# A change to a kernel

A Trainium2 kernel in raw Bass. Each change is traced through the code before it is run; then its result is given, and at the end why.

## The inputs

From the reference program:

~~~python
D_MODEL = 1024
BATCH = 1
SEQ = 512
DEPTH = 1
GRID_W = 64
CTX_LEN = 256
DN_HEADS = 4
DN_DK = 128
DN_DV = 128
DN_QK = DN_HEADS * DN_DK
DN_WIDTH = DN_HEADS * DN_DV
DN_CONV_DIM = 2 * DN_QK + DN_WIDTH
SHORT_CONV = 7
CHUNK = 64
CF_CH = 512
CF_K = 31
D_MIX = DN_WIDTH + CF_CH
OFF_Z = DN_CONV_DIM
OFF_BA = OFF_Z + DN_WIDTH
OFF_CF = OFF_BA + 4 * DN_HEADS
D_IN = OFF_CF + 2 * CF_CH
N_EXPERTS = 64
TOP_K = 6
N_GROUPS = 8
TOPK_GROUPS = 4
D_EXPERT = 256
D_SHARED = 256
ROUTED_SCALE = 2.5
MOE_BLOCK = 128
EPS = 1e-6
DEPTH_2 = 2
N_MIXERS = 2
N_RWKV = (DEPTH_2 + N_MIXERS - 1) // N_MIXERS
N_MLA = DEPTH_2 // N_MIXERS
NORM_EPS = 1e-6
RWKV_HEAD = 64
RWKV_HEADS = D_MODEL // RWKV_HEAD
DECAY_LORA = 64
ICLR_LORA = 64
GN_EPS = 64e-5
N_DIR = 2
MLA_HEADS = 16
QK_NOPE = 64
QK_ROPE = 32
V_HEAD = 64
Q_LORA = 384
KV_LORA = 256
MLA_GATE = MLA_HEADS * V_HEAD
MLA_IN = Q_LORA + KV_LORA + QK_ROPE + MLA_GATE
ROPE_THETA = 10000.0
Q_BLOCK = 128
_drawn_inputs = setup_inputs
def setup_inputs(seed=0):
    out = dict(first_inputs(seed))
    for name, value in second_inputs(seed + 1).items():
        if name != "x":
            out[name + "_2"] = value
    return out
def setup_inputs(seed=0):
    import zlib
    import numpy as np
    out = dict(_drawn_inputs(seed))
    spreads = {}
    factors = {'ctx': 3.147,
     'c_ctx': 4.871,
     'g_mix': 3.051,
     'dn_norm_g': 3.258,
     'cf_ln_g': 3.809,
     'cf_ln_b': 4.56,
     'g_final': 2.72,
     'norm_g_2': 3.564,
     'rwkv_w1_2': 8.0,
     'rwkv_w2_2': 8.0,
     'rwkv_a0_2': 8.0,
     'rwkv_k_k_2': 3.235,
     'rwkv_k_a_2': 3.672,
     'rwkv_lnx_g_2': 7.849,
     'rwkv_lnx_b_2': 8.0,
     'mla_q_norm_g_2': 8.0,
     'mla_w_qb_2': 3.534,
     'mla_kv_norm_g_2': 8.0}
    for name, (base, spread) in spreads.items():
        noise = np.random.default_rng([zlib.crc32(name.encode()), seed]).standard_normal(out[name].shape)
        drawn = base * np.exp(spread * noise) if base else spread * noise
        out[name] = jnp.asarray(drawn.astype(out[name].dtype))
    for name, factor in factors.items():
        out[name] = (out[name] * factor).astype(out[name].dtype)
    return out
~~~

## The kernel

This version passes the check below. Parts that the changes do not touch are left out, as marked.

~~~python
from contextlib import ExitStack, contextmanager
import concourse.bass as bass
from concourse import mybir
F32 = mybir.dt.float32
ALU = mybir.AluOpType
ACT = mybir.ActivationFunctionType
AX = mybir.AxisListType
P = 128
D = 1024
KD = D // P
TC, TX = 256, 512
NT = (TC + TX) // P
# ... lines 13 to 29 left out
HD = 64
# ... lines 31 to 61 left out
    def wait(self, back=0):
# ... lines 63 to 73 left out
RC = 32
FA_, FR_, FB_, FK_ = range(4)
# ... lines 76 to 80 left out
def constants():
# ... lines 82 to 99 left out
    out[:, MIX_COL + 4:SLOT_COL] = (s_ // HD == t_ // HD)
# ... lines 101 to 103 left out
    for d in range(2):
        at = PAIR_COL + d * (LANE_COL - PAIR_COL) // 2
        out[:, at:at + 2 * HD + RC] = 1
        out[:, at + HD:at + HD + RC] = (u < s) if d == 0 else (u > s)
        at += 2 * HD + RC
        out[:, at:at + RC + HD] = 1
# ... lines 110 to 125 left out
    half = 16
# ... lines 127 to 130 left out
    for at in (0, 64):
# ... lines 132 to 135 left out
    at, where = 0, {}
# ... lines 137 to 148 left out
def load_parameters(K, I):
# ... lines 150 to 166 left out
    with ExitStack() as c, phase(nc, "consts_in rows_in turned cols_done x_in eps_set") as (block, S):
# ... lines 168 to 171 left out
        def _(sp):
# ... lines 173 to 175 left out
            for where, rows, dst in ((WHERE_A, rows_a, ra), (WHERE_B, rows_b, rb)):
                for name, src in rows.items():
                    sp.dma_start(dst[where[name]:where[name] + src.shape[0], :], src).then_inc(S["rows_in"], 16)
# ... lines 179 to 202 left out
def modulation(K, vectors, w, b, N, row, rows_needed=None):
# ... lines 204 to 243 left out
def spread(K, row, columns, broadcasts):
    nc = K.nc
    with ExitStack() as c, phase(nc, "sel_a sel_set turned cols_done spread_done copied") as (block, S):
# ... lines 247 to 271 left out
        def _(dve):
            dve.wait_ge(S["turned"], 1)
            for n, (_, gain, dst) in enumerate(columns):
                src = K.bank[0][:, n * KD * 2:(n + 1) * KD * 2].rearrange("p (k r) -> p k r", r=2)
                if gain is None:
                    dve.tensor_copy(dst, src).then_inc(S["cols_done"], 1)
                else:
                    for r in range(2):
                        dve.scalar_tensor_tensor(out=dst[:, :, r], in0=src[:, :, r], scalar=1.0, in1=gain,
# ... lines 281 to 299 left out
        N = len(tiles)
# ... lines 301 to 350 left out
def mixer_inputs(K, I, C, zT, cfa, cfs, ba):
# ... lines 352 to 358 left out
    NU = 3
    with ExitStack() as c, phase(nc, names) as (block, S):
        w_in = (S["w_in0"], S["w_in1"], S["w_in2"])
        U = c.enter_context(sbuf(nc, "conv_in", [P, NU, UC + UX], F32))
# ... lines 363 to 436 left out
        def _(dve):
            dve.wait_ge(S["pads"], 4)
            tap_done = (S["tap_c"], S["tap_x"])
            for f in range(NQKV):
                dve.wait_ge(S["qkv_out"], f + 1)
                for tap in range(TAPS):
                    col = WHERE_B["dn_conv_w"] + tap * NQKV + f
                    wt = K.colB[:, col:col + 1]
                    for seg, (u0, c0, n, done) in enumerate(((0, 0, TC, S["conv_c"]), (UC, TC, TX, S["conv_x"]))):
                        src, dst = U[:, f % NU, u0 + tap:u0 + tap + n], C[:, f, c0:c0 + n]
                        if tap == 0:
                            ins = dve.tensor_scalar(dst, src, wt, None, ALU.mult)
                        else:
                            dve.wait_ge(tap_done[seg], f * (TAPS - 1) + tap)
                            ins = dve.scalar_tensor_tensor(out=dst, in0=src, scalar=wt, in1=dst,
# ... lines 452 to 457 left out
    N = 2 * H1
# ... lines 459 to 501 left out
def turn_back(K, sources, destinations):
    nc = K.nc
    with phase(nc, "turned_a turned_b out_a out_b") as (block, S):
        @block.tensor
        def _(pe):
            for n, src in enumerate(sources):
                for lo, hi, b, turned, out in ((0, 4, 0, S["turned_a"], S["out_a"]), (4, NT, 1, S["turned_b"], S["out_b"])):
                    if n >= 2:
                        pe.wait_ge(out, n - 1)
                    for j in range(lo, hi):
                        tr = pe.transpose(K.bank[2 * (n % 2) + b][:, (j - lo) * P:(j - lo + 1) * P],
                                          src[:, j * P:(j + 1) * P], K.ident)
# ... lines 514 to 587 left out
def delta_gates(K, I, ba, G):
    nc = K.nc
    with ExitStack() as c, phase(nc, "par_in a_step d_step sums gl_out") as (block, S):
        def buf(name):
            return c.enter_context(sbuf(nc, name, [P, 2, NT, H1], F32))
# ... lines 593 to 595 left out
        W = NT * H1
        @block.sync
        def _(sp):
            for n, src in enumerate((I["dn_a_log"], I["dn_dt_bias"])):
                sp.dma_start(par[:, n, :, :], src[0].partition_broadcast(P)).then_inc(S["par_in"], 16)
            sp.wait_ge(S["par_in"], 32)
        @block.vector
        def _(dve):
# ... lines 604 to 617 left out
            for d in range(2):
                step(dve.tensor_copy(G["cumg"][:, d, :, :], K.bank[0][:, d * W:(d + 1) * W]
                                     .rearrange("p (j h) -> p j h", h=H1)))
            step(dve.tensor_copy(gl[:, :, :, :], K.bank[1][:, 0:2 * W]
# ... lines 622 to 641 left out
        def _(pe):
            pe.wait_ge(S["d_step"], 6)
            for d in range(2):
                gd = g[:, d, :, :].rearrange("p j h -> p (j h)")
                pe.matmul(K.bank[0][:, d * W:(d + 1) * W], K.inc[d], gd, start=True, stop=True)
                mm = pe.matmul(K.bank[1][:, d * W:(d + 1) * W], K.ones, gd, start=True, stop=True)
# ... lines 648 to 651 left out
        def buf(name):
            return c.enter_context(sbuf(K.nc, f"inv_{name}{d}", [P, 4, P], F32))
# ... lines 654 to 710 left out
def delta_step(K, C, Ktok, Vtok, G, O, St, tile_of, with_output):
    nc = K.nc
    names = "st_f st_b mm_f mm_b v_f v_b a_f a_b p_f p_b"
    with ExitStack() as c, phase(nc, names) as (block, S):
        def buf(name, d):
            return c.enter_context(sbuf(nc, f"{name}{d}", [P, 4, P], F32))
# ... lines 717 to 732 left out
        def _(pool):
            for d in dirs:
                j = tile_of[d]
                step = Chain(pool, ps[d])
                for q, src in ((GC, G["cumg"]), (BETA, G["beta"]), (EGC, G["egc"]), (EKD, G["ekd"]), (EGL, G["egl"])):
                    step.put(pool.tensor_copy(gcj[d][:, q, :], src[:, d, bass.ds(j, 1), :]
# ... lines 739 to 914 left out
    N = len(tiles)
# ... lines 916 to 965 left out
        buf = lambda name, shape: c.enter_context(sbuf(nc, "rt_" + name, shape, F32))
# ... lines 967 to 1024 left out
    N = len(weights)
# ... lines 1026 to 1116 left out
def forget(pool, sems):
    for sem in sems:
# ... lines 1119 to 1125 left out
        buf = lambda name, shape, dt=F32: c.enter_context(sbuf(nc, "dp_" + name, shape, dt))
# ... lines 1127 to 1246 left out
def slots_start(K, Wb, Hg, h_rows, idx, cols, tile, weights):
    with phase(K.nc, "in0 in1 zeroed copied got0 got1") as (block, S):
# ... lines 1249 to 1255 left out
        def _(dve):
            dve.memset(Hg[:, :, :], 0.0).then_inc(S["zeroed"], 1)
        @block.tensor
        def _(pe):
            pe.wait_ge(S["zeroed"], 1)
        @block.scalar
        def _(act):
            act.wait_ge(S["zeroed"], 1)
        @block.gpsimd
        def _(pool):
            pool.tensor_copy(cols[:, 0:2], idx[:, bass.ds(tile, 2)]).then_inc(S["copied"], 1)
            pool.wait_ge(S["copied"], 1)
            pool.wait_ge(S["zeroed"], 1)
# ... lines 1269 to 1442 left out
def mixture(K, I, scratch):
# ... lines 1444 to 1446 left out
    src = lambda e: tuple(a[0][bass.ds(e, 1)].rearrange("o k n -> (o k) n")
                          for a in (I["exp_w_gate"], I["exp_w_up"], I["exp_w_down"]))
    shared = (I["sh_w_gate"][0], I["sh_w_up"][0], I["sh_w_down"][0])
    with ExitStack() as c:
# ... lines 1451 to 1457 left out
        with ExitStack() as c2:
# ... lines 1459 to 1464 left out
            owner = lambda u: src(nc.values_load(extra[0:1, bass.ds(u + 1, 1)], engines=(mybir.EngineType.SP,),
                                                 min_val=0, max_val=NE - 1))
            in_use = nc.values_load(extra[0:1, 0:1], min_val=0, max_val=FURTHER)
            slots_start(K, Wb, Hg, h_rows, idx, cols, 0, (src(0), src(1)))
            with nc.Fori(0, NE // AT_ONCE - 1) as n:
                e = n * AT_ONCE
                step(e, [src(e + t) for t in range(2, AT_ONCE)], [src(e + AT_ONCE), src(e + AT_ONCE + 1)], True)
            step(NE - AT_ONCE, [src(n) for n in range(NE - AT_ONCE + 2, NE)], [owner(0), owner(1)], True)
# ... lines 1473 to 1477 left out
        with phase(nc, "zeroed") as (block, S):
            @block.vector
            def _(dve):
                dve.memset(acc[:, :, :], 0.0).then_inc(S["zeroed"], 1)
# ... lines 1482 to 1577 left out
def rwkv_prepare(K, I, rw, tw, ta):
    nc = K.nc
    with ExitStack() as c0:
# ... lines 1581 to 1596 left out
        two = (0, 1)
# ... lines 1598 to 1601 left out
        heads = lambda t: t.rearrange("p (h n) -> p h n", n=HD)
        wide = lambda ap: ap.unsqueeze(2).broadcast_to([P, H2, HD])
        names = " ".join(f"{n}{s}" for n in ("in_k", "in_rv", "lowered", "mm", "v", "a", "p", "stored") for s in two)
        with nc.Fori(0, NT // 2) as pair:
            with phase(nc, names) as (block, S):
# ... lines 1607 to 1678 left out
                def _(dve):
# ... lines 1680 to 1686 left out
                    for s in two:
                        step = steps[s]
                        step.put(dve.memset(st[s][:, 3, :], 0.0))
                        for a, (dst, base) in enumerate(((lw[s], w0), (aa[s], a0))):
                            dve.wait_ge(mm[s], a + 1)
                            for d in range(2):
                                for half in range(2):
                                    part = slice(half * 512, (half + 1) * 512)
# ... lines 1695 to 1716 left out
def rwkv_features(K, I, rw, fm, lane_in, lane_out, Dg):
    nc = K.nc
    CH, CT = P // RC, KD
    names = ("lw_in0 lw_in1 raw_in0 raw_in1 masks_in f_mm exp_done turned scaled decay_out l_mm l_out fm_st0 fm_st1 "
             "l_st0 l_st1 lane_ld lane_st entered lane_step lane_done diag_set")
    with ExitStack() as c, phase(nc, names) as (block, S):
        buf = lambda name, shape: c.enter_context(sbuf(nc, "rf_" + name, shape, F32))
        IN = buf("in", [P, 2, 5, D])
        E = buf("exps", [P, 2, 2, CT, CH, RC + 1])
        F = buf("features", [P, 2, 4, CT, CH, RC])
# ... lines 1727 to 1733 left out
        N = len(units)
        ORDER = ((FA_, 1), (FB_, 3), (FK_, 2), (FR_, 0))
        own = lambda d: slice(d == 0, RC + (d == 0))
        before = lambda d: slice(d == 1, RC + (d == 1))
        @block.sync
        def _(sp):
            def load(n):
                i, d, j = units[n]
                s, rows = n % 2, slice(j * P, (j + 1) * P)
# ... lines 1743 to 1747 left out
            def store(n):
                s = n % 2
                for m, (a, _) in enumerate(ORDER):
                    sp.wait_ge(S["scaled"], 8 * n + 2 * m + 2)
                    sp.dma_start(fm[n, a], F[:, s, a, :, :, :].rearrange("p k c t -> p (k c t)")).then_inc(fm_st[s], 16)
# ... lines 1753 to 1768 left out
            sp.dma_start(mx[:, :, :], I["consts"][:, FUTURE_COL:FUTURE_COL + 2 * CH * (RC + 1)]
                         .rearrange("p (d n) -> p d n", d=2)).then_inc(S["masks_in"], 16)
            sp.dma_start(lm[:, :, :], I["consts"][:, LANE_COL:LANE_COL + RC * RC].rearrange("p (s t) -> p s t", t=RC))\
                .then_inc(S["masks_in"], 16)
# ... lines 1773 to 1787 left out
        def _(pe):
            def future(n):
# ... lines 1790 to 1794 left out
                for k in range(CT):
                    W = CH * (RC + 1)
                    m = pe.matmul(K.bank[k // 3][:, (k % 3) * W:(k % 3 + 1) * W], IN[:, s, 4, k * P:(k + 1) * P],
# ... lines 1798 to 1812 left out
            def cross(n):
# ... lines 1814 to 1816 left out
                for k in range(CT):
                    for ch in range(CH):
                        for q in range(2):
                            r = slice(q * HD, (q + 1) * HD)
                            m = pe.matmul(K.bank[6 + q][ch * RC:(ch + 1) * RC, k * RC:(k + 1) * RC],
                                          F[r, s, FB_, k, ch, :], F[r, s, FA_, k, ch, :], start=True, stop=True)
                m.then_inc(S["l_mm"], 1)
            pe.wait_ge(S["masks_in"], 32)
# ... lines 1825 to 1831 left out
        def _(act):
            def exps(n):
                s = n % 2
                if n >= 2:
                    act.wait_ge(S["scaled"], 8 * (n - 1))
                    act.wait_ge(S["decay_out"], n - 1)
                for b, (k0, k1) in enumerate(((0, 3), (3, 6), (6, 8))):
                    act.wait_ge(S["f_mm"], 3 * n + b + 1)
                    src = K.bank[b][:, 0:(k1 - k0) * CH * (RC + 1)].rearrange("p (k c t) -> p k c t", c=CH, t=RC + 1)
                    act.activation(E[:, s, 0, k0:k1, :, :], src, ACT.Exp, scale=-1.0).then_inc(S["exp_done"], 1)
                    act.activation(E[:, s, 1, k0:k1, :, :], src, ACT.Exp).then_inc(S["exp_done"], 1)
            def cross_out(n):
                s = n % 2
                act.wait_ge(S["l_mm"], n + 1)
                if n >= 2:
                    act.wait_ge(l_st[s], 16 * CH * (n // 2))
                for q in range(2):
                    act.activation(LC[:, s, q::2, :], K.bank[6 + q][:, 0:CT * RC].rearrange("p (k t) -> p k t", t=RC),
                                   ACT.Copy).then_inc(S["l_out"], 1)
            exps(0)
            for n in range(N):
                if n + 1 < N:
                    exps(n + 1)
                cross_out(n)
        @block.gpsimd
        def _(pool):
            for n, (i, d, j) in enumerate(units):
                pool.wait_ge(S["exp_done"], 6 * (n + 1))
                at = 0 if d == 0 else RC
                pool.tensor_copy(Dg[:, d, :, j * CH:(j + 1) * CH].unsqueeze(3), E[:, n % 2, 1, :, :, at:at + 1])\
                    .then_inc(S["decay_out"], 1)
        @block.vector
        def _(dve):
            step = Chain(dve, S["lane_step"])
            def scale(n):
                i, d, j = units[n]
                s = n % 2
                dve.wait_ge(S["exp_done"], 6 * (n + 1))
                if n >= 2:
                    dve.wait_ge(fm_st[s], 16 * 4 * (n // 2))
                    dve.wait_ge(S["l_mm"], n - 1)
                for m, (a, _) in enumerate(ORDER):
                    e = E[:, s, 0 if a in (FA_, FR_) else 1, :, :, before(d) if a == FA_ else own(d)]
                    for half in range(2):
                        u = 8 * n + 2 * m + half
                        dve.wait_ge(S["turned"], u + 1)
                        hs = slice(4 * half, 4 * half + 4)
                        src = K.bank[3 + u % 3][:, :].rearrange("p (k c t) -> p k c t", c=CH, t=RC)
                        if a == FA_:
                            ins = dve.scalar_tensor_tensor(out=F[:, s, a, hs, :, :], in0=src, scalar=-1.0,
                                                           in1=e[:, hs], op0=ALU.mult, op1=ALU.mult)
                        else:
                            ins = dve.tensor_tensor(F[:, s, a, hs, :, :], src, e[:, hs], ALU.mult)
                        ins.then_inc(S["scaled"], 1)
            def lanes(i):
                h = P // 2
                dve.wait_ge(S["lane_ld"], 16 * (i + 1))
                if i:
                    dve.wait_ge(S["lane_done"], 2 * i)
                dve.tensor_tensor(wk[0:h, :, :], lin[0:h, :, :], lm[0:h, :, :], ALU.mult).then_inc(S["entered"], 1)
                dve.tensor_tensor(wk[h:P, :, :], lin[h:P, :, :].rearrange("p s t -> p t s"), lm[h:P, :, :], ALU.mult)\
                    .then_inc(S["entered"], 1)
                dve.wait_ge(S["entered"], 2 * i + 2)
                for k in range(1, RC - 1):
                    n = RC - 1 - k
                    part = pr[:, 0:k * n].rearrange("p (s t) -> p s t", t=n)
                    step(dve.tensor_tensor(part, wk[:, 0:k, k:k + 1].broadcast_to([P, k, n]),
                                           wk[:, k:k + 1, k + 1:RC].broadcast_to([P, k, n]), ALU.mult))
                    step(dve.tensor_tensor(wk[:, 0:k, k + 1:RC], wk[:, 0:k, k + 1:RC], part, ALU.add))
                dve.memset(wk[:, :, :].rearrange("p s t -> p (s t)")[:, 0::RC + 1], 1.0).then_inc(S["diag_set"], 1)
                dve.wait_ge(S["diag_set"], i + 1)
                if i:
                    dve.wait_ge(S["lane_st"], 16 * i)
                dve.tensor_copy(lo[0:h, :, :], wk[0:h, :, :]).then_inc(S["lane_done"], 1)
                dve.tensor_copy(lo[h:P, :, :], wk[h:P, :, :].rearrange("p s t -> p t s")).then_inc(S["lane_done"], 1)
            for i in range(NT):
                scale(2 * i)
                scale(2 * i + 1)
                if i:
                    lanes(i - 1)
            lanes(NT - 1)
def rwkv_scan(K, I, rw, Y, fm, lane_out, Dg):
# ... lines 1914 to 1925 stand in the diff
        RV = buf("right", [P, 2, CH, H2, HD])
        AM, W1 = buf("am", [P, H2, P]), buf("w", [P, 2, H2, P])
# ... lines 1928 to 1935 stand in the diff
        E_, O_ = slice(0, HD), slice(HD, P)
        vside = (slice(HD, HD + RC), slice(RC, HD))
        sside = (slice(HD + RC, P), slice(0, RC))
        SCB, AB, WB, SAB, SB, YB = (0, 1), (2, 3), 4, 5, 6, 7
        @block.sync
        def _(sp):
            def load(u, half):
                i, d, j = units[u]
                g = 8 * u + 4 * half
                ks, hs = slice(4 * half, 4 * half + 4), slice(8 * half, 8 * half + 8)
                if u:
# ... lines 1947 to 1956 stand in the diff
                    rs = slice(ch * RC, (ch + 1) * RC)
                    sp.dma_start(TB[rs, hs, rs], lane_out[u].rearrange("(h c) (s t) -> c s h t", c=CH, t=RC)[ch][:, hs])\
                        .then_inc(t_in[half], 16)
# ... lines 1960 to 1968 stand in the diff
                            sp.dma_start(RV[vside[p], u % 2, ch, p::2, :], v[:, p::2, :]).then_inc(v_in[u % 2], 16)
            sp.dma_start(mk[:, :, :], I["consts"][:, PAIR_COL:LANE_COL].rearrange("p (d n) -> p d n", d=2))\
                .then_inc(S["masks_in"], 16)
            sp.wait_ge(S["preset"], 8)
            sp.wait_ge(S["zeroed"], 4)
            for u in range(N):
                load(u, 0)
                load(u, 1)
        @block.gpsimd
        def _(pool):
            pool.memset(TB[:, :, :], 0.0).then_inc(S["zeroed"], 1)
# ... lines 1980 to 1991 stand in the diff
                if k % 4 == 0:
                    inputs(u, k // 4)
                if u == 0 and k == 0:
                    pe.wait_ge(S["preset"], 8)
                pe.wait_ge(S["sc_out"], 2 * g)
                for ch in range(CH):
                    for sides, lhs in ((sside, (BT[E_, k, ch, :], BT[O_, k, ch, :])),
                                       (vside, (KI[E_, k, ch, HD:W], KI[O_, k, ch, 0:RC]))):
                        for p, part in enumerate((E_, O_)):
                            m = pe.matmul(K.bank[SCB[p]][sides[p], ch * P:ch * P + W], lhs[p], RI[part, k, ch, :],
                                          start=True, stop=True)
                m.then_inc(S["sc_mm"], 1)
                pe.wait_ge(S["a_out"], 2 * g)
                for ch in range(CH):
                    for p, part in enumerate((E_, O_)):
                        m = pe.matmul(K.bank[AB[p]][ch * RC:(ch + 1) * RC, 0:W], AT[part, k, ch, :], KI[part, k, ch, :],
                                      start=True, stop=True)
                m.then_inc(S["a_mm"], 1)
            def carry(u, k):
                g = 8 * u + k
                pe.wait_ge(S["a_out"], 2 * g + 2)
                pe.wait_ge(S["w_out"], g)
                for p in range(2):
                    h = 2 * k + p
                    m = pe.matmul(K.bank[WB][:, p * P:(p + 1) * P], AM[:, h, :], TB[:, h, :], start=True, stop=True)
                m.then_inc(S["w_mm"], 1)
            def solve(u, q):
                n, ch = CH * u + q, chunk(u, q)
                if q == 0:
                    pe.wait_ge(S["w_out"], 8 * (u + 1))
                    pe.wait_ge(v_in[u % 2], 16 * 2 * CH * (u // 2 + 1))
                if q or u >= 2:
                    pe.wait_ge(S["s_out"], 2 * n if q else 2 * CH * (u - 1))
                pe.wait_ge(S["sa_out"], 2 * n)
                for k in range(CT):
                    for p in range(2):
                        h = 2 * k + p
                        m = pe.matmul(K.bank[SAB][sside[p], k * HD:(k + 1) * HD], W1[:, u % 2, h, ch * RC:(ch + 1) * RC],
                                      RV[:, u % 2, ch, h, :], start=True, stop=True)
                m.then_inc(S["sa_mm"], 1)
            def state(u, q):
# ... lines 2033 to 2039 stand in the diff
                    for p, part in enumerate((E_, O_)):
                        h = 2 * k + p
                        m = pe.matmul(K.bank[SB][part, k * HD:(k + 1) * HD], LS[u % 2][:, p, k, ch, RC:W],
                                      RV[:, u % 2, ch, h, :], start=True, stop=True)
                m.then_inc(S["s_mm"], 1)
            def output(u, q):
                n, ch = CH * u + q, chunk(u, q)
                if q % 2 == 0:
                    pe.wait_ge(S["y_out"], n // 2)
                for k in range(CT // 2):
                    for p in range(2):
                        for hg in range(2):
                            h = 8 * hg + 2 * k + p
                            at = (2 * (q % 2) + hg) * RC
                            m = pe.matmul(K.bank[YB][at:at + RC, (2 * k + p) * HD:(2 * k + p + 1) * HD],
                                          LS[u % 2][:, p, 4 * hg + k, ch, 0:RC], RV[:, u % 2, ch, h, :], start=True, stop=True)
                m.then_inc(S["y_mm"], 1)
            def slot(u):
                for q in range(CH):
                    if u >= 0:
                        solve(u, q)
                    if u + 1 < N:
                        prepare(u + 1, 2 * q)
                        if q:
                            carry(u + 1, 2 * q - 1)
                    if u >= 0:
                        state(u, q)
                        if q < CH - 1:
                            output(u, q)
                    if u + 1 < N:
                        prepare(u + 1, 2 * q + 1)
                        carry(u + 1, 2 * q)
                    if u >= 0 and q == CH - 1:
                        output(u, q)
                if u + 1 < N:
                    carry(u + 1, CT - 1)
            for u in range(-1, N):
                slot(u)
        @block.vector
        def _(dve):
            def scores(u, k):
                g = 8 * u + k
                d = units[u][1]
                dve.wait_ge(S["sc_mm"], g + 1)
                if k == 0 and u >= 2:
                    dve.wait_ge(S["y_mm"], CH * (u - 1))
                for p, part in enumerate((O_, E_)):
                    h = 2 * k + p
                    dve.tensor_tensor(LS[u % 2][part, p, k, :, :],
                                      K.bank[SCB[p]][part, :].rearrange("p (c n) -> p c n", c=CH)[:, :, 0:W],
                                      mk[part, d, RC + 2 * HD:].unsqueeze(1).broadcast_to([HD, CH, W]), ALU.mult)\
                        .then_inc(S["sc_out"], 1)
                dve.wait_ge(S["a_mm"], g + 1)
                if g >= 8:
                    dve.wait_ge(S["w_mm"], g - 7)
                for p in range(2):
                    h = 2 * k + p
                    dst = AM[:, h, 0:W] if p == 0 else AM[:, h, RC:P]
                    m = mk[:, d, 0:W] if p == 0 else mk[:, d, HD:HD + W]
                    dve.tensor_tensor(dst, K.bank[AB[p]][:, 0:W], m, ALU.mult).then_inc(S["a_out"], 1)
            def state(u, q):
                n = CH * u + q
                d = units[u][1]
                dve.wait_ge(S["s_mm"], n + 1)
                nu, nq = (u, q + 1) if q < CH - 1 else (u + 2, 0)
                if nu >= N:
                    nu, nq = u, 0
                ch = chunk(nu, nq)
                at = units[nu][2] * CH + ch
                for p, part in enumerate((E_, O_)):
                    dve.tensor_tensor(RV[part, u % 2, ch, p::2, :],
                                      K.bank[SB][part, :].rearrange("p (k n) -> p k n", n=HD),
                                      Dg[part, d, :, at:at + 1].broadcast_to([HD, CT, HD]), ALU.mult)\
                        .then_inc(S["s_out"], 1)
            for p, part in enumerate((E_, O_)):
                ident = K.ident[part, part]
                wide = ident.unsqueeze(1).broadcast_to([HD, CH, HD])
                for k in range(CT):
                    a = dve.tensor_copy(RI[part, k, :, RC:W], wide)
                a.then_inc(S["preset"], 1)
                for k in range(CT):
                    a = dve.tensor_copy(KI[part, k, :, 0:HD] if p == 0 else KI[part, k, :, RC:W], wide)
                a.then_inc(S["preset"], 1)
                for s in range(2):
                    for k in range(CT):
                        a = dve.tensor_copy(LS[s][part, p, k, :, RC:W], wide)
                    a.then_inc(S["preset"], 1)
            dve.wait_ge(S["zeroed"], 4)
            dve.wait_ge(S["masks_in"], 16)
# ... lines 2129 to 2137 left out
        def _(act):
            def solved(u, q):
                n, ch = CH * u + q, chunk(u, q)
                act.wait_ge(S["sa_mm"], n + 1)
                for p in range(2):
                    act.activation(RV[sside[p], u % 2, ch, p::2, :],
                                   K.bank[SAB][sside[p], :].rearrange("p (k n) -> p k n", n=HD), ACT.Copy)\
                        .then_inc(S["sa_out"], 1)
            def carried(u, k):
                g = 8 * u + k
                act.wait_ge(S["w_mm"], g + 1)
                act.activation(W1[:, u % 2, 2 * k:2 * k + 2, :], K.bank[WB][:, 0:2 * P].rearrange("p (h t) -> p h t", h=2),
                               ACT.Copy).then_inc(S["w_out"], 1)
            def read(u, q):
# ... lines 2152 to 2154 left out
                act.wait_ge(S["y_mm"], n + 1)
                if b >= 2:
                    act.wait_ge(y_st[b % 2], 16 * 4 * (b // 2))
                act.activation(yb[:, b % 2, :], K.bank[YB][:, :], ACT.Copy).then_inc(S["y_out"], 1)
                act.wait_ge(S["y_out"], b + 1)
                for m in range(2):
                    t0 = j * P + chunk(u, q - 1 + m) * RC
                    for hg in range(2):
                        at = (2 * m + hg) * RC
                        act.dma_start(Y[d, t0:t0 + RC, hg * 512:(hg + 1) * 512], yb[at:at + RC, b % 2, :])\
                            .then_inc(y_st[b % 2], 16)
            act.wait_ge(S["zeroed"], 4)
            for u in range(-1, N):
# ... lines 2168 to 2176 left out
                if u + 1 < N:
                    carried(u + 1, CT - 1)
            for s in range(2):
                act.wait_ge(y_st[s], 16 * 4 * N)
def rwkv_readout(K, I, rw, Y, oT):
    nc = K.nc
    with ExitStack() as c0:
# ... lines 2184 to 2191 left out
        two = (0, 1)
# ... lines 2193 to 2195 left out
        heads = lambda t: t[:, :].rearrange("p (h n) -> p h n", n=HD)
        wide = lambda ap: ap.unsqueeze(2).broadcast_to([P, H2, HD])
        names = " ".join(f"{n}{s}" for n in ("in_y", "in_bonus", "in_gate", "v", "shifted", "sq_done", "rms_done",
                                             "turned", "out_a", "out_b") for s in two)
        with nc.Fori(0, NT // 2) as pair:
            with phase(nc, names) as (block, S):
# ... lines 2202 to 2218 left out
                def _(dve):
                    steps = [Chain(dve, S[f"v{s}"]) for s in two]
                    for s in two:
# ... lines 2222 to 2225 left out
                        step(dve.tensor_scalar(st[s][:, 0, :], st[s][:, 0, :], 1.0 / HD, None, ALU.mult))
# ... lines 2227 to 2245 left out
                def _(act):
# ... lines 2247 to 2249 left out
                    for s in two:
                        act.wait_ge(S[f"v{s}"], 5)
                        act.activation(st[s][:, 2, :], st[s][:, 1, :], ACT.Sqrt, bias=K.gneps[:, :], scale=1.0 / HD)\
# ... lines 2253 to 2265 left out
def move_tokens(K, src, dst, name):
    with phase(K.nc, name) as (block, S):
        @block.sync
        def _(sp):
            sp.dma_start(dst, src).then_inc(S[name], 16)
            sp.wait_ge(S[name], 16)
def load_context(K, src):
    with phase(K.nc, "x_in") as (block, S):
        @block.sync
        def _(sp):
            sp.dma_start(K.X[:, 0:JC, :], src.rearrange("(j p) n -> p j n", p=P)).then_inc(S["x_in"], 16)
            sp.wait_ge(S["x_in"], 16)
def second_modulation(K, I, layer):
    nc = K.nc
    gain = K.colA[:, WHERE_A["norm_g_2"] + layer * KD:WHERE_A["norm_g_2"] + (layer + 1) * KD]
    with ExitStack() as c:
# ... lines 2282 to 2284 left out
        spread(K, row, [(0, None, K.mods[:, 0, 1, :, :]), (D, gain, K.mods[:, 0, 0, :, :])],
               [(0, 2 * D, K.gate[:, 0, :]), (1, 2 * D, K.gate[:, 1, :])])
def rwkv_layer(K, I, scratch, dbg):
# ... lines 2288 to 2304 left out
    with ExitStack() as c:
        Dg = c.enter_context(sbuf(nc, "rwkv_decay", [P, 2, KD, NT * P // RC], F32))
        fm, lane_in, lane_out = scratch["features"], scratch["lane_in"], scratch["lane_out"]
        rwkv_features(K, I, rw, fm, lane_in, lane_out, Dg)
        move_tokens(K, K.X[:, :, :], scratch["tokens"].rearrange("(j p) n -> p j n", p=P), "x_out")
        rwkv_scan(K, I, rw, Y, fm, lane_out, Dg)
# ... lines 2311 to 2321 left out
def mla_inputs(K, I, qc, kvc, ssq, gT, kT):
# ... lines 2323 to 2326 left out
    with ExitStack() as c, phase(nc, names) as (block, S):
# ... lines 2328 to 2383 left out
        def _(dve):
# ... lines 2385 to 2395 left out
            for h, r in enumerate((slice(NOPE, QK), slice(0, ROPE))):
# ... lines 2397 to 2403 left out
def mla_latents(K, qc, kvc, ssq, qcT, kvT):
    nc = K.nc
    units = [(0, j) for j in range(JX)] + [(1, j) for j in range(NT)]
    NU = len(units)
# ... lines 2408 to 2441 left out
def attention(K, I, qcT, kvT, gT, kT, oT):
# ... lines 2443 to 2445 left out
    names = ("wq_in0 wq_in1 wkv_in0 wkv_in1 k_mm v_mm qn_mm qr_mm k_out vq_out qn_out rope rope_out "
             "sc_mm max_done nb_done exp_done inv_done norm_done turned pt_a pt_b o_mm o_out q_zero wr_zero")
    with ExitStack() as c, phase(nc, names) as (block, S):
        buf = lambda name, shape: c.enter_context(sbuf(nc, "at_" + name, shape, F32))
# ... lines 2450 to 2459 left out
        nope = (slice(0, HD), slice(HD, 2 * HD))
        rope = (slice(NOPE, QK), slice(0, ROPE))
        half = ROPE // 2
# ... lines 2463 to 2465 left out
        def _(sp):
            for p in range(PAIRS):
# ... lines 2468 to 2470 left out
                for h in range(2):
                    off = (2 * p + h) * 2 * HD
                    for part in range(2):
                        sp.dma_start(wkv[:, s, :, part, h * HD:(h + 1) * HD],
                                     w_kvb[:, :, off + part * HD:off + (part + 1) * HD]).then_inc(wkv_in[s], 16)
# ... lines 2476 to 2479 left out
                for h in range(2):
                    off, at = (2 * p + h) * QK, rope[h].start
                    for dst, first, n in ((wq[:, s, :, h * HD:(h + 1) * HD], 0, NOPE),
# ... lines 2483 to 2487 left out
        def _(pe):
# ... lines 2489 to 2518 left out
            def scores(p):
# ... lines 2520 to 2522 left out
                for u in range(8):
# ... lines 2524 to 2530 left out
                    mm.then_inc(S["sc_mm"], 1)
            def weighted(p):
# ... lines 2533 to 2548 left out
                for kt in range(NT):
                    for h in range(2):
                        mm = pe.matmul(K.bank[7][h * HD:(h + 1) * HD, :], V[:, s, kt, h * HD:(h + 1) * HD],
# ... lines 2552 to 2560 left out
        def _(act):
            def projected(p):
                s = p % 2
                act.wait_ge(S["k_mm"], p + 1)
                if p >= 2:
                    act.wait_ge(S["sc_mm"], 8 * (p - 1))
# ... lines 2567 to 2613 left out
        def _(dve):
            def rotate(p):
# ... lines 2616 to 2619 left out
                if p >= 2:
                    dve.wait_ge(S["sc_mm"], 8 * (p - 1))
# ... lines 2622 to 2635 left out
            def softmax(p):
                for u in range(8):
                    n = 8 * p + u
                    b = 2 * (u % 2)
                    dve.wait_ge(S["sc_mm"], n + 1)
# ... lines 2641 to 2685 left out
def build(nc, I, out, scratch, dbg=None, stop=None):
# ... lines 2687 to 2695 left out
        K.eps, K.one, K.gneps = sb("eps", [P, 1]), sb("one", [P, 1]), sb("gneps", [P, 1])
# ... lines 2697 to 2701 left out
        part = lambda n: K.const[:, n * P:(n + 1) * P]
# ... lines 2703 to 2708 left out
        K.before = part(2)
# ... lines 2710 to 2731 left out
    if dbg is None or name not in dbg:
# ... lines 2733 to 2738 left out
def first_model(K, I, scratch, dbg, stop):
    nc = K.nc
    cols = lambda name, n, off=0: K.colA[:, WHERE_A[name] + off:WHERE_A[name] + off + n]
    with ExitStack() as c1:
        sb = lambda name, shape, stack=c1: stack.enter_context(sbuf(nc, name, shape, F32))
        with ExitStack() as c:
# ... lines 2745 to 2747 left out
            spread(K, row,
# ... lines 2749 to 2754 left out
        with ExitStack() as c:
            C = sb("conv_out", [P, NQKV, TT], c)
# ... lines 2757 to 2776 left out
            with phase(nc, "zeroed") as (block, S):
                @block.vector
                def _(dve):
                    for t in (*St, O):
                        dve.memset(t[:, :, :], 0.0).then_inc(S["zeroed"], 1)
# ... lines 2782 to 2790 left out
        output_projection(K, headsT, I["w_out"][0], lambda j: K.gate[:, 0, :], range(JC, NT), JC)
# ... lines 2792 to 2799 left out
INPUTS = ['x', 'c', 'ctx', 'c_ctx', 'w_mod', 'b_mod', 'g_mix', 'g_ffn', 'w_in', 'w_out', 'dn_conv_w', 'dn_a_log',
# ... lines 2801 to 2809 left out
def kernel(**inputs):
# ... lines 2811 to 2822 left out
    scratch = {n: nc.dram_tensor("scratch_" + n, shape, F32, kind="Internal").ap() for n, shape in SCRATCH.items()}
# ... lines 2824 to 2826 left out
~~~

## The check

Each version is built for the chip and then run in the instruction-level simulator with its race detector on. The run must end, and the outputs must be finite and agree with the reference within bounds. A version can fail by a data race, a semaphore race, a deadlock, NaN or inf, wrong values, a read of memory that it has not written, or a refusal by the build. The simulator fills memory that was never written with NaN and refuses most reads of bytes that still belong to an earlier tile.

## Change 1, to the kernel above

~~~diff
--- before.py
+++ after.py
@@ -1914,12 +1914,12 @@
     nc = K.nc
     CH, CT = P // RC, KD
     W = RC + HD
-    names = ("ra_in0 ra_in1 b_in0 b_in1 k_in0 k_in1 t_in0 t_in1 lr_in0 lr_in1 v_in0 v_in1 masks_in preset zeroed "
-             "sc_mm sc_out a_mm a_out w_mm w_out sa_mm sa_out s_mm s_out y_mm y_out y_st0 y_st1")
+    names = ("ra_in0 ra_in1 b_in0 b_in1 k_in0 k_in1 t_in0 t_in1 v_in0 v_in1 masks_in preset zeroed "
+             "spread0 spread1 sc_mm sc_out a_mm a_out w_mm w_out sa_mm sa_out s_mm s_out y_mm y_out y_st0 y_st1")
     with ExitStack() as c, phase(nc, names) as (block, S):
         buf = lambda name, shape: c.enter_context(sbuf(nc, "rs_" + name, shape, F32))
         RI, KI = buf("r_ident", [P, CT, CH, W]), buf("k_ident", [P, CT, CH, W])
-        AT, BT = buf("a", [P, CT, CH, RC]), buf("b", [P, CT, CH, RC])
+        AT, BT, KT, RT = (buf(n, [P, CT, CH, RC]) for n in "abkr")
         TB = buf("inverse", [P, H2, P])
         LS = [K.X[:, :, :].rearrange("p j n -> p (j n)").rearrange("p (e k c n) -> p e k c n", e=2, k=CT, c=CH),
               buf("left", [P, 2, CT, CH, W])[:, :, :, :, :]]
@@ -1928,8 +1928,8 @@
         yb = buf("y", [P, 2, 512])
         mk = buf("masks", [P, 2, 2 * HD + RC + W])
         pair_in = lambda n: (S[n + "0"], S[n + "1"])
-        ra_in, b_in, k_in, t_in, lr_in, v_in, y_st = (pair_in(n) for n in ("ra_in", "b_in", "k_in", "t_in", "lr_in",
-                                                                          "v_in", "y_st"))
+        ra_in, b_in, k_in, t_in, v_in, y_st, spread_ = (pair_in(n) for n in ("ra_in", "b_in", "k_in", "t_in",
+                                                                          "v_in", "y_st", "spread"))
         units = [(i, d, SCAN_TILES[d][i]) for i in range(NT) for d in range(2)]
         N = len(units)
         chunk = lambda u, q: q if units[u][1] == 0 else CH - 1 - q
@@ -1947,10 +1947,11 @@
                     sp.wait_ge(S["a_mm"], g - 4)
                 src = lambda a: fm[u, a].rearrange("p (k c t) -> p k c t", c=CH, t=RC)[:, ks]
                 sp.dma_start(BT[:, ks, :, :], src(FB_)).then_inc(b_in[half], 16)
-                sp.dma_start(RI[:, ks, :, 0:RC], src(FR_)).then_inc(ra_in[half], 16)
-                sp.dma_start(KI[E_, ks, :, HD:W], src(FK_)[E_]).then_inc(k_in[half], 16)
-                sp.dma_start(KI[O_, ks, :, 0:RC], src(FK_)[O_]).then_inc(k_in[half], 16)
-                sp.dma_start(AT[:, ks, :, :], src(FA_)).then_inc(ra_in[half], 16)
+                sp.dma_start(AT[:, ks, :, :], src(FA_)).then_inc(b_in[half], 16)
+                if u:
+                    sp.wait_ge(spread_[half], 5 * u)
+                sp.dma_start(RT[:, ks, :, :], src(FR_)).then_inc(ra_in[half], 16)
+                sp.dma_start(KT[:, ks, :, :], src(FK_)).then_inc(k_in[half], 16)
                 if u:
                     sp.wait_ge(S["w_mm"], g - 4)
                 for ch in range(CH):
@@ -1960,9 +1961,6 @@
                 if half == 0:
                     if u >= 2:
                         sp.wait_ge(S["y_mm"], CH * (u - 1))
-                    for p, part in enumerate((E_, O_)):
-                        sp.dma_start(LS[u % 2][part, p, :, :, 0:RC], fm[u, FR_].rearrange("p (k c t) -> p k c t", c=CH, t=RC)[part])\
-                            .then_inc(lr_in[u % 2], 16)
                     for ch in range(CH):
                         v = rw[V_, j * P + ch * RC:j * P + (ch + 1) * RC, :].rearrange("t (h n) -> t h n", n=HD)
                         for p in range(2):
@@ -1980,12 +1978,31 @@
             pool.memset(AM[:, :, :], 0.0).then_inc(S["zeroed"], 1)
             pool.memset(RV[:, 0, :, :, :], 0.0).then_inc(S["zeroed"], 1)
             pool.memset(RV[:, 1, :, :, :], 0.0).then_inc(S["zeroed"], 1)
+            pool.wait_ge(S["preset"], 8)
+            for u in range(N):
+                for half in range(2):
+                    g = 8 * u + 4 * half
+                    ks = slice(4 * half, 4 * half + 4)
+                    if u:
+                        pool.wait_ge(S["a_mm"], g - 4)
+                    pool.wait_ge(ra_in[half], 16 * (u + 1))
+                    pool.tensor_copy(RI[:, ks, :, 0:RC], RT[:, ks, :, :]).then_inc(spread_[half], 1)
+                    pool.wait_ge(spread_[half], 5 * u + 1)
+                    pool.wait_ge(k_in[half], 16 * (u + 1))
+                    pool.tensor_copy(KI[E_, ks, :, HD:W], KT[E_, ks, :, :]).then_inc(spread_[half], 1)
+                    pool.wait_ge(spread_[half], 5 * u + 2)
+                    pool.tensor_copy(KI[O_, ks, :, 0:RC], KT[O_, ks, :, :]).then_inc(spread_[half], 1)
+                    pool.wait_ge(spread_[half], 5 * u + 3)
+                    if u >= 2:
+                        pool.wait_ge(S["y_mm"], CH * (u - 1))
+                    for p, part in enumerate((E_, O_)):
+                        pool.tensor_copy(LS[u % 2][part, p, ks, :, 0:RC], RT[part, ks, :, :]).then_inc(spread_[half], 1)
+                        pool.wait_ge(spread_[half], 5 * u + 4 + p)
         @block.tensor
         def _(pe):
             def inputs(u, half):
-                for sems in (ra_in, k_in):
-                    pe.wait_ge(sems[half], 32 * (u + 1))
-                pe.wait_ge(b_in[half], 16 * (u + 1))
+                pe.wait_ge(spread_[half], 5 * u + 3)
+                pe.wait_ge(b_in[half], 32 * (u + 1))
                 pe.wait_ge(t_in[half], 16 * CH * (u + 1))
             def prepare(u, k):
                 g = 8 * u + k
@@ -2033,7 +2050,8 @@
                 n, ch = CH * u + q, chunk(u, q)
                 if q == 0:
                     pe.wait_ge(S["sc_out"], H2 * (u + 1))
-                    pe.wait_ge(lr_in[u % 2], 32 * (u // 2 + 1))
+                    for half in range(2):
+                        pe.wait_ge(spread_[half], 5 * (u + 1))
                 pe.wait_ge(S["sa_out"], 2 * n + 2)
                 pe.wait_ge(S["s_out"], 2 * n)
                 for k in range(CT):
~~~

### Trace

1. The diff, hunk by hunk.
 - Names: `lr_in0 lr_in1` leave and `spread0 spread1` enter, so the semaphore count is unchanged.
 - Buffers: `KT` and `RT` join `AT` and `BT`, each [128, 8, 4, 32] F32.
 - Tuple: `spread_` replaces `lr_in`.
 - SP load: AT counts on `b_in`; R and K land in RT and KT behind `spread_[half] >= 5*u`; the LS DMAs are removed.
 - Pool: after the memsets, five copies per (u, half) into RI, KI (two) and LS (two).
 - PE `inputs`: `spread_ >= 5u+3` and `b_in >= 32(u+1)`.
 - PE `state`, q == 0: `spread_[0]` and `spread_[1]` at `5*(u+1)`.

2. Space. RT and KT cost 8*4*32*4 = 4096 bytes per partition each, 8192 together. Printed scan buffers: RI and KI 24576, AT/BT/KT/RT 16384, TB 8192, left 24576, RV 32768, AM 8192, W1 16384, yb 4096, mk 2*256*4 = 2048. That is 137216. X adds 24576 and Dg 1536, giving 163328. The Trainium skill's SBUF page gives about 208 KiB usable, 212992 bytes. Some 49 KB remain for constants and gates whose full list is left out. No printed line threatens the limit.

3. Names and operands. `for n in "abkr"` gives rs_a, rs_b, rs_k, rs_r, distinct from rs_r_ident and rs_k_ident, and unpacks in the order AT, BT, KT, RT. Each pool copy is SBUF to SBUF, F32, on the same partitions: `RI[:, ks, :, 0:RC]` from `RT[:, ks, :, :]` is [128,4,4,32] on both sides; the KI copies are [64,4,4,32], with `HD:W` = 64:96 and `0:RC` = 0:32. LS has shape [64,4,4,32]. No operand is in PSUM, so GpSimd may take them all.

4. Do the right values reach the right places? Old KI: E_ got K at HD:W, O_ got K at 0:RC. The new copies write the same slots. Old LS: `[part, p, :, :, 0:RC]` from FR_ on the same part. The new copies cover k 0..3, then 4..7, from `RT[part, ks]`. RI gets FR_ in 0:RC. The identities at `RI[..., RC:W]`, KI's other columns and `LS[..., RC:W]` are preset by the vector block and never touched by the copies. Same contents.

5. First trip, u=0. SP waits preset 8 and zeroed 4, then loads BT, AT, RT, KT without further gates. Pool has issued four memsets and waits preset 8. DVE produces 4 preset increments per p, 8 in all, before any wait of its own, so no cycle exists. Pool then waits ra_in[0] >= 16 and copies RI (spread0=1), waits k_in[0] >= 16, copies both KI halves (3), and both LS sides (5). PE `inputs(0,0)` asks 3, b_in 32 (BT plus AT) and t_in 64. All are reachable.

6. Could the counts be met by the wrong DMA? The DMA page warns that two DMAs in flight on one semaphore defeat partial counts. BT and AT share b_in[half], but PE waits for the whole 32(u+1), and the next pair follows `a_mm >= g-4`, which PE raises only after that wait. ra_in and k_in carry one DMA per unit and half; the next is issued after `spread_ >= 5u`, hence after pool saw the earlier one complete. Only full totals are consumed.

7. Overwrites of RT and KT. For u=1, half 0, SP waits spread0 >= 5, the fifth copy of unit 0. All readers (copies 1, 4, 5 for RT; 2, 3 for KT) are finished, since pool also waits on each copy before issuing the next. These waits make 5u+1..5u+5 arrive strictly in order, so 5u+3 does mean RI and both KI copies. For u=11, SP waits 55 and the final total is 60.

8. Overwrites of RI and KI. Pool waits `a_mm >= g-4`. For u=1, half 0, that is 4: prepare(0,3) has ended, including its preceding score matmuls, since the TensorE page says matmuls complete in program order. For half 1 the value is 8, which is prepare(0,7). AT and BT take the same threshold on SP. Closed.

9. Overwrites of LS. Its readers in 0:RC are the `output` matmuls of unit u-2. Pool waits `y_mm >= CH*(u-1)`: u=2 gives 4, all outputs of unit 0; u=11 gives 40, units 0..9. Does DVE `scores` clash? It writes `LS[part, p]` with p=0 on O_ and p=1 on E_, while pool writes p=0 on E_ and p=1 on O_. These are disjoint partitions at each p. LS[0] lies on K.X, moved out by `move_tokens` in an earlier phase; presets precede pool through preset 8.

10. Does the reader see LS? `state(u,0)` waits both halves at 5(u+1), and `output(u,q)` follows it on PE in `slot`: `state` precedes every `output`, also for q=3. The removed lr_in wait stood at the same place, so its coverage survives.

11. Deadlock through the new pool order? Take slot(2), preparing unit 3. PE needs spread0 >= 18. Pool must first finish unit 2, whose LS copies need y_mm >= 4, raised in slot(0). Copies of unit 3 half 0 need a_mm >= 20, prepare(2,3) in slot(1). SP's load(3,0) needs spread0 >= 15, y_mm >= 8 (slot(1)) and w_mm >= 20 (slot(1)). For half 1, prepare(3,4) needs spread1 >= 18; pool must complete LS half 0 with y_mm >= 8, available from slot(1); SP needs a_mm >= 24, spread1 >= 15 and w_mm >= 24, the last raised by `carry(2,7)` at the end of slot(1). No requirement points forward. At the last unit, state(11,0) asks 60 in slot(11), whose pool work needs y_mm >= 40 from slot(9). It drains.

12. Tail. Pool waits for its final copies itself, and through ra_in and k_in for the last RT and KT loads; PE waits b_in, t_in and v_in. The v loads and TB loads keep their w_mm and y_mm gates. Nothing stays in flight.

13. Weighing. The riskiest new access is pool writing `LS[u % 2][part, p, ks, :, 0:RC]` beside outputs and scores; `pool.wait_ge(S["y_mm"], CH * (u - 1))` closes it against reads, and disjoint partitions against scores. The reuse of RT is closed by `sp.wait_ge(spread_[half], 5 * u)`. The unseen share of SBUF is the residual doubt. The forecast is a pass.

Verdict before the run: it passes the check (chance of passing: 91 in 100).

### Result

The version passed the check.

## Why change 1 passed

A near version failed with a data race:

~~~text
RaceCondition: Serialization hazard (Pool instruction with Q7 core 4 reading SBUF partitions 64-79 then Pool instruction with Q7 core 0 reading SBUF partitions 64-79): the earlier instruction is Pool instruction #348 and engine Pool is only synchronized with Pool instructions through #347 when the current instruction issues; two Q7 cores both reading, or both writing, the same 16 SBUF partitions at the same time can corrupt data and hang the Pool engine (seen on trn2 hardware). Make the Pool engine wait for the earlier instruction's completion before it issues the current one.
Earlier instruction:
[cut]
~~~

From that version to this one:

~~~diff
--- before.py
+++ after.py
@@ -1988,11 +1988,15 @@
                     pool.wait_ge(ra_in[half], 16 * (u + 1))
                     pool.tensor_copy(RI[:, ks, :, 0:RC], RT[:, ks, :, :]).then_inc(spread_[half], 1)
+                    pool.wait_ge(spread_[half], 5 * u + 1)
                     pool.wait_ge(k_in[half], 16 * (u + 1))
                     pool.tensor_copy(KI[E_, ks, :, HD:W], KT[E_, ks, :, :]).then_inc(spread_[half], 1)
+                    pool.wait_ge(spread_[half], 5 * u + 2)
                     pool.tensor_copy(KI[O_, ks, :, 0:RC], KT[O_, ks, :, :]).then_inc(spread_[half], 1)
+                    pool.wait_ge(spread_[half], 5 * u + 3)
                     if u >= 2:
                         pool.wait_ge(S["y_mm"], CH * (u - 1))
                     for p, part in enumerate((E_, O_)):
                         pool.tensor_copy(LS[u % 2][part, p, ks, :, 0:RC], RT[part, ks, :, :]).then_inc(spread_[half], 1)
+                        pool.wait_ge(spread_[half], 5 * u + 4 + p)
         @block.tensor
         def _(pe):
~~~

The easiest break was inside the new Pool sequence. The settled Q7 mapping counts cores from the operand's start partition. The full-width copy into `RI[:, ks, :, 0:RC]` reads RT's partitions 64-79 with core 4. `pool.tensor_copy(KI[O_, ks, :, 0:RC], KT[O_, ks, :, :])` starts at 64, so core 0 reads those same partitions, though in another buffer.

The deciding rule comes from the message: two Q7 cores must not both read, or both write, the same 16 partitions at once. The near version had no Pool self-waits among the five copies, and its message reports core 4 and then core 0 reading 64-79. The RI copy followed by the KI `O_` copy is the likely pair, since the message names no buffers.

Here `pool.wait_ge(spread_[half], 5 * u + 1)` puts the RI copy's completion before both KI copies. The reverse turn, from the last `O_` copy into LS to the next full-width RI copy, is closed by `pool.wait_ge(spread_[half], 5 * u + 4 + p)` at p = 1. The opening full-width memsets are complete too: SP passes `sp.wait_ge(S["zeroed"], 4)` before the loads that raise `ra_in`, on which Pool waits.

Between engines, `a_mm`, `y_mm` and the 5u thresholds hold, as traced.

On a chip. No chip run of this version is shown, and a pass in the simulator leaves that open.

The trace in hindsight. The forecast was right, but the main hazard was never named. Step 7 recorded the protecting fact, "pool also waits on each copy before issuing the next", and used it only for RT/KT reuse and count order. Steps 8, 9 and 11 soundly close the engine-to-engine reuse and the deadlock question.

Step 13 is false in "The riskiest new access is pool writing `LS[u % 2][part, p, ks, :, 0:RC]` beside outputs and scores": the near version's run shows the riskier access is a copy starting at partition 64 beside one starting at 0. The other recounted figures hold, among them 137216 and 163328 bytes, and thresholds 18, 40 and 60.

Step 2 left an open doubt about unseen SBUF buffers; the pass settles that it builds.

To carry over. When work moves to Pool as compute copies with different start partitions, work out which Q7 core reads and which writes each 16 partitions in each copy, reads of unrelated buffers included, and find a completion wait or an explicit drain between any two copies, adjacent or not, where the core that reads, or the core that writes, the same 16 partitions changes.
